# A change to a kernel

A Trainium2 kernel in raw Bass. Each change is traced through the code before it is run; then its result is given, and at the end why.

## The inputs

From the reference program:

~~~python
D_MODEL = 2048
BATCH = 1
SEQ = 256
DEPTH = 1
CONV_CH = 1024
CONV_K = 31
N_HEADS = 8
QK_NOPE = 128
QK_ROPE = 64
V_HEAD = 128
QK_HEAD = QK_NOPE + QK_ROPE
Q_LORA = 768
KV_LORA = 512
ATTN_CH = N_HEADS * V_HEAD
MIX_WIDTH = CONV_CH + ATTN_CH
IN_COLS = 2 * CONV_CH + Q_LORA + KV_LORA + QK_ROPE
ROPE_THETA = 10000.0
Q_BLOCK = 128
D_FF = ((8 * D_MODEL // 3 + 255) // 256) * 256
EPS = 1e-6
POOL_WIDTH = D_MODEL // 2
POOL_WINDOWS = (2, 4, 8, 16)
POOL_GROUP = POOL_WIDTH // len(POOL_WINDOWS)
LRU_WIDTH = D_MODEL // 2
LRU_HEADS = 8
LRU_HEAD_DIM = LRU_WIDTH // LRU_HEADS
CONV_WIDTH = 4
LRU_C = 8.0
MIX_WIDTH_2 = POOL_WIDTH + LRU_WIDTH
IN_PROJ_WIDTH = POOL_WIDTH + 2 * LRU_WIDTH
PEER_HEADS = 8
PEER_N_KEYS = 128
PEER_N_EXPERTS = PEER_N_KEYS * PEER_N_KEYS
PEER_D_KEY = 256
PEER_HALF = PEER_D_KEY // 2
PEER_TOPK = 16
PEER_CHUNK = 128
_drawn_inputs = setup_inputs
def setup_inputs(seed=0):
    out = dict(first_inputs(seed))
    for name, value in second_inputs(seed + 1).items():
        if name != "x":
            out[name + "_2"] = value
    return out
def setup_inputs(seed=0):
    import zlib
    import numpy as np
    out = dict(_drawn_inputs(seed))
    spreads = {}
    factors = {'conv_ln_b': 3.154,
     'norm1_g_2': 3.928,
     'pool_b_2': 7.617,
     'pool_scale_2': 18.987,
     'conv_b_2': 12.506,
     'gate_a_b_2': 64.0,
     'gate_x_b_2': 50.406,
     'norm2_g_2': 30.272,
     'norm_f_g_2': 7.851}
    for name, (base, spread) in spreads.items():
        noise = np.random.default_rng([zlib.crc32(name.encode()), seed]).standard_normal(out[name].shape)
        drawn = base * np.exp(spread * noise) if base else spread * noise
        out[name] = __import__('jax').numpy.asarray(drawn.astype(out[name].dtype))
    for name, factor in factors.items():
        out[name] = (out[name] * factor).astype(out[name].dtype)
    return out
~~~

## The kernel

This version passes the check below. Parts that the changes do not touch are left out, as marked.

~~~python
from contextlib import ExitStack
import numpy as np
import concourse.bass as bass
from concourse import mybir
ALU = mybir.AluOpType
ACT = mybir.ActivationFunctionType
AX = mybir.AxisListType
F32 = mybir.dt.float32
F32R = mybir.dt.float32r
I32 = mybir.dt.int32
U32 = mybir.dt.uint32
P = 128
S = 256
TT = S // P
D = 2048
DT = D // P
CONV_CH = 1024
CT = CONV_CH // P
CONV_K = 31
HEADS = 8
NOPE, ROPE, VH = 128, 64, 128
QK = NOPE + ROPE
QLT = 768 // P
KVT = 512 // P
DFF = 5632
FT = DFF // P
EPS = 1e-6
# ... lines 28 to 36 left out
TOPK = 16
HSLOTS = TT * TOPK
# ... lines 39 to 44 left out
KU = 8
CG = 256
HCH = 16
CHUNKS = [(c, min(HCH, FT - c)) for c in range(0, FT, HCH)]
def unit_plan():
# ... lines 50 to 54 left out
    unit, piece, plain, free = {}, {}, {}, []
    n_piece = n_plain = 0
    for name, n, split in seq:
        unit[name], piece[name], plain[name] = len(free), n_piece, n_plain
        for _ in range(n):
# ... lines 60 to 62 left out
            else:
                n_plain += 1
# ... lines 65 to 71 stand in the diff
LATE = ("ffn", "n1", "n2")
SPLITS = {"in1": 0, "out1": 1, "ffn": 2, "in2": 3, "out2": 4}
# ... lines 74 to 81 left out
def param_columns():
    at, col = {}, 0
# ... lines 84 to 88 left out
def build(nc, A, out):
    PC, NPARAM = param_columns()
    n_param_dmas = sum(len(t) for t in PARAM_TILES)
    with ExitStack() as ctx:
        def sem(name):
            return ctx.enter_context(nc.semaphore(name))
# ... lines 95 to 101 left out
        def sb(name, region, start, shape, dt=F32):
            return nc.alloc_sbuf_tensor_at(name, shape, dt, offset=place[region] + 4 * start)
# ... lines 104 to 106 left out
        xhi = sb("xhi", "xhi", 0, [P, DT, S], F32R)
        xlo = sb("xlo", "xlo", 0, [P, DT, S], F32R)
        res = sb("res", "res", 0, [P, DT, S])
        tmp = sb("tmp", "tmp", 0, [P, DT, S])
        mix = sb("mix", "mix", 0, [P, DT, S])
        r_at = [0]
        def keep(name, shape, dt=F32):
            n = int(np.prod(shape[1:]))
            t = sb(name, "rest", r_at[0], shape, dt)
            r_at[0] += -(-n // 8) * 8
            assert r_at[0] <= 4736
            return t
        par = keep("par", [P, NPARAM])
        ident = keep("ident", [P, P])
        ones = keep("ones", [P, P])
        rotT = keep("rotT", [ROPE, ROPE])
        mask = keep("mask", [P, 3, P])
        meansq = keep("meansq", [P, S])
# ... lines 125 to 130 stand in the diff
        idx_r = keep("idx_r", [P, GR], I32)
        w_r = keep("w_r", [P, HSLOTS])
        gate = keep("gate", [P, SLOTS])
        expert = keep("expert", [P, SLOTS], I32)
        dots = keep("dots", [P, SLOTS])
        sq_sum = keep("sq_sum", [P, 2, S])
        sq_r = keep("sq_r", [P, 2, 2, S])
# ... lines 138 to 143 stand in the diff
        kv_lat = sb("kv_lat", "arena", 5872, [P, KVT, S])
        k_raw = sb("k_raw", "arena", 6896, [P, S])
# ... lines 146 to 176 left out
        row = [sb(f"row{n}", ("res", "xlo")[n // 2], n % 2 * D, [P, D]) for n in range(GR)]
# ... lines 178 to 188 left out
        cposf = sb("cposf", "xhi", 3904, [P, 2, TT, TOPK])
        gain_f = sb("gain_f", "raw", 0, [P, D])
# ... lines 191 to 197 stand in the diff
        w_hi = sem("w_hi")
        w_lo = sem("w_lo")
        piece_used = sem("piece_used")
        plain_used = sem("plain_used")
        x_hi = sem("x_hi")
        x_lo = sem("x_lo")
        const_ready = sem("const_ready")
# ... lines 205 to 210 stand in the diff
        norm_sum = sem("norm_sum")
        norm_inv = sem("norm_inv")
        norm_rstd = sem("norm_rstd")
        norm_out = sem("norm_out")
        in1_ready = sem("in1_ready")
        u_ready = sem("u_ready")
        conv_step = sem("conv_step")
        mean_sum = sem("mean_sum")
        centred = sem("centred")
# ... lines 220 to 222 left out
        freq_done = sem("freq_done")
        trig_arg = sem("trig_arg")
# ... lines 225 to 229 left out
        s_max = sem("s_max")
        exp_ready = sem("exp_ready")
        prob_ready = sem("prob_ready")
        pT_done = sem("pT_done")
# ... lines 234 to 240 stand in the diff
        z_scaled = sem("z_scaled")
        z_hi = sem("z_hi")
# ... lines 243 to 247 left out
        res1_ready = sem("res1_ready")
# ... lines 249 to 253 left out
        res2_ready = sem("res2_ready")
# ... lines 255 to 298 left out
        def tiles_before(n):
            return sum(k for m, k in NORMS[:n] if m not in LATE)
        def two_tiles(a, g, i=None):
            return a[:, 2 * g:2 * g + 2, :] if i is None else a[:, bass.ds(i * 4 + 2 * g, 2), :]
        def col(name, t=0, n=1):
            return par[:, PC[name] + t:PC[name] + t + n]
# ... lines 305 to 312 left out
        IN1_COLS = [c for j in range(4) for c in (j * CG, CONV_CH + j * CG)] + [2 * CONV_CH + j * CG for j in range(5)]
        IN2_COLS = [CONV_CH + j * CG for j in range(4)] + [j * CG for j in range(4)] + [2 * CONV_CH + j * CG for j in range(4)]
        block = ctx.enter_context(nc.Block())
# ... lines 316 to 322 stand in the diff
                split, count = FREE[unit - RING]
                s = w_lo if split else plain_used
                if i is None:
                    sp.wait_ge(s, count)
                else:
                    sp.wait_ge(s, i * step + (count - step))
            def split_unit(unit, src, k=KU):
                dst = raw[:, unit % RING, 0:k * CG].rearrange("p (k c) -> p k c", k=k)
                sp.dma_start(dst, src).then_inc(slot_full[unit % RING], 16)
            def block_of(w, k0, k, cols, c=CG):
                return w[0, k0 * P:(k0 + k) * P, cols:cols + c].rearrange("(k p) c -> p k c", p=P)
            def group(unit, w, cols):
                for half in range(2):
                    slot_free(unit + half)
                    split_unit(unit + half, block_of(w, half * KU, KU, cols))
            def groups(unit, n, parts):
# ... lines 339 to 343 left out
                with sp.Fori(1, n) as i:
                    for j, (w, cols, step, k0, k) in enumerate(parts):
                        for half in range(2):
                            u = unit + 2 * j + half
# ... lines 348 to 355 stand in the diff
                    if name == "conv_w_lo":
                        src = A["conv_w"][0, 0:16, :]
                    elif name == "conv_w_hi":
                        src = A["conv_w"][0, 16:CONV_K, :]
                    else:
                        src = A[name][0]
                        if len(src.shape) == 1:
                            src = src.rearrange("(a n) -> a n", a=1)
# ... lines 364 to 369 stand in the diff
            u = UNIT0["kraw"]
            slot_free(u)
            c = 2 * CONV_CH + (QLT + KVT) * P
            sp.dma_start(plain(u, DT, ROPE), block_of(A["w_in"], 0, DT, c, ROPE)).then_inc(slot_full[u % RING], 16)
            for hd in range(HEADS):
                u = UNIT0["uq"] + hd
                slot_free(u)
                sp.dma_start(plain(u, QLT, QK), block_of(A["w_uq"], 0, QLT, hd * QK, QK)).then_inc(slot_full[u % RING], 16)
            for n in range(HEADS // 2):
# ... lines 379 to 381 left out
                sp.dma_start(plain(u, KVT, c), block_of(A["w_ukv"], 0, KVT, n * c, c)).then_inc(slot_full[u % RING], 16)
# ... lines 383 to 413 left out
        def _(pool):
            steps = [0]
            def link(ins):
                steps[0] += 1
                ins.then_inc(const_step, 1)
                pool.wait_ge(const_step, steps[0])
# ... lines 420 to 460 left out
            for n, table in enumerate(("peer_u_2", "peer_v_2")):
                with pool.Fori(0, PH) as hd:
                    for j in range(HSLOTS):
                        done = n * SLOTS + j
                        if n == 0 and j % TOPK == 0:
                            pool.wait_ge(sel_ready, hd * TT + (j // TOPK + 1))
# ... lines 467 to 474 left out
                                                     bass.IndirectOffsetOnAxis(ap=idx_r[:, j % GR:j % GR + 1], axis=0))\
                            .then_inc(row_full[j % GR], 16)
# ... lines 477 to 499 stand in the diff
                    pe.wait_ge(norm_inv, n)
                for t in range(tiles):
                    if t % 4 == 0:
                        pe.wait_ge(norm_sq, sq_count(n, t // 4))
                    last = mm(pnorm, ones[:], sq[:, t, :], start=(t == 0), stop=(t == tiles - 1))
                last.then_inc(norm_sum, 1)
            def wide_total(name):
                n = NI[name]
                pe.wait_ge(norm_inv, n)
# ... lines 509 to 515 stand in the diff
                    for f in range(2):
                        n = piece + 2 * half + f
# ... lines 518 to 523 stand in the diff
                        for t in range(k):
                            last = mm(banks[f][:, 0:S], wlo[:, n % 4, t, :], xh[:, half * k + t, :], start=False,
                                      stop=(half == 1 and t == k - 1))
                        last.then_inc(piece_used, 1)
            PAIRS = (pl[0:2], pl[2:4])
            def layer(piece, turns, ready, done=0, first=0, **k):
                with pe.Fori(first, turns) as i:
                    for j in range(2):
                        pe.wait_ge(ready, i * 2 + (done + j + 1))
# ... lines 533 to 542 stand in the diff
            pe.wait_ge(slot_full[u % RING], landed(u))
            pe.wait_ge(in1_ready, 14)
# ... lines 545 to 549 left out
            pe.wait_ge(norm_out, tiles_before(NI["q"] + 1))
            pe.wait_ge(in1_ready, 16)
            for hd in range(HEADS):
# ... lines 553 to 558 left out
                for t in range(QLT):
                    mm(pl[n][:, at:at + S], w[:, t, 0:NOPE], q_lat[:, t, :], start=(t == 0), stop=(t == QLT - 1))
# ... lines 561 to 566 stand in the diff
                u = UNIT0["ukv"] + n
# ... lines 568 to 574 left out
                for tt in range(TT):
                    for t in range(KVT):
# ... lines 577 to 591 stand in the diff
                    pe.wait_ge(s_ready, hd - 1)
                for qt, at, n in ((0, 0, P), (1, P, S)):
                    q = slice(qt * P, (qt + 1) * P)
                    mm(pl[hd % 2][:, at:at + n], q_nope[:, hd, q], k_nope[:, hd, 0:n], start=True, stop=False)
                    last = mm(pl[hd % 2][:, at:at + n], q_pe[0:ROPE, hd, q], k_pe[0:ROPE, 0:n], start=False, stop=True)
                last.then_inc(s_done, 1)
# ... lines 598 to 608 stand in the diff
                    pe.wait_ge(pT_ready, hd - 1)
# ... lines 610 to 615 stand in the diff
                v = slice(hd * VH, (hd + 1) * VH)
# ... lines 617 to 627 stand in the diff
                    k = pairs + 1
# ... lines 629 to 636 stand in the diff
                        pe.wait_ge(down_ready, 2 + 8 * c)
                    group(PIECE0[f"gu{c}"] + 4, PAIRS[1], i=i, step=8)
# ... lines 639 to 643 left out
                pe.wait_ge(gate_scaled, pairs + 1)
# ... lines 645 to 654 stand in the diff
            for n in range(2):
# ... lines 656 to 709 left out
            for n in range(PH):
# ... lines 711 to 715 left out
                if n == 0:
# ... lines 717 to 719 left out
                    for m in range(8):
                        t, f4 = m // 4, m % 4
# ... lines 722 to 729 left out
        def _(act):
            activation = nc.scalar.activation
            def copy(o, i):
                return nc.scalar.activation(o, i, ACT.Copy)
            def four(bank):
                return bank[:].rearrange("p (a b) -> p a b", a=4)
            def two(bank):
                return bank[:].rearrange("p (a b) -> p a b", a=2)
            def norm_squares(n, src, sq):
                tiles = NORMS[n][1]
                for t in range(0, tiles, 4):
                    e = min(t + 4, tiles)
                    activation(sq[:, t:e, :], src[:, t:e, :], ACT.Square).then_inc(norm_sq, 1)
            def norm_root(n):
                act.wait_ge(norm_inv, n + 1)
                if n:
                    act.wait_ge(norm_out, tiles_before(n))
                activation(rstd[:], invms[:], ACT.Sqrt).then_inc(norm_rstd, 1)
            def weights_hi(unit, piece, k=KU, i=None, step=0):
                for half in range(2):
                    u = unit + half
                    act.wait_ge(slot_full[u % RING], landed(u) if i is None else i * (2 * step) + landed(u))
                    w = raw[:, u % RING, 0:k * CG].rearrange("p (k f c) -> p k f c", k=k, f=2)
                    for f in range(2):
                        n = piece + 2 * half + f
# ... lines 755 to 784 stand in the diff
                a, b = PAIRS[g % 2]
# ... lines 786 to 797 left out
                activation(dst[:, 1, :], b[:, 0:S], fn).then_inc(in1_ready, 1)
            PAIRS = (pl[0:2], pl[2:4])
# ... lines 800 to 805 stand in the diff
            act.wait_ge(in1_ready, 15)
            norm_squares(NI["q"], q_lat, tmp)
# ... lines 808 to 810 left out
            for n in range(HEADS // 2):
                act.wait_ge(plain_used, PLAIN0["uq"] + 2 * n + 2)
# ... lines 813 to 832 stand in the diff
            act.wait_ge(conv_silu, CT)
            norm_squares(NI["conv"], mix, conv_a)
# ... lines 835 to 837 left out
            def exponentials(hd):
                b = hd % 2 * 512
                act.wait_ge(s_max, hd + 1)
# ... lines 841 to 843 left out
                activation(prob[:, b:b + P], score[:, b:b + P], ACT.Exp, bias=small[:, m:m + 1],
# ... lines 845 to 862 stand in the diff
            norm_root(NI["attn"])
            act.wait_ge(norm_out, tiles_before(NI["attn"] + 1))
            for t in range(0, DT, 4):
                copy(xhi[:, t:t + 4, :], mix[:, t:t + 4, :]).then_inc(x_hi, 1)
            def layer(name, turns, ready, dst, sq):
                u, n = UNIT0[name], PIECE0[name]
                act.sem_inc(ready, 2)
                def out(g, i=None):
                    act.wait_ge(piece_used, n + 4 * (g + 1) if i is None else i * 8 + (n + 4 * (g + 1)))
                    for a, fn, done in ((sq, ACT.Square, norm_sq), (dst, ACT.Copy, ready)):
                        for f in range(2):
                            t = 2 * g + f
                            d = a[:, t, :] if i is None else a[:, bass.ds(i * 4 + t, 1), :].rearrange("p a b -> p (a b)")
                            last = activation(d, PAIRS[g % 2][f][:, 0:S], fn)
                        last.then_inc(done, 1)
                weights_hi(u + 2, n + 4)
                out(0)
                with act.Fori(1, turns) as i:
                    weights_hi(u, n, i=i, step=8)
                    out(-1, i)
                    weights_hi(u + 2, n + 4, i=i, step=8)
                    out(0, i)
                out(2 * turns - 1)
# ... lines 886 to 892 stand in the diff
                def gate_out(i=None):
                    act.wait_ge(gate_scaled, pairs + 2 if i is None else i + (pairs + 2))
                    activation(silu[:], silu[:], ACT.Silu).then_inc(silu_ready, 1)
                def hidden_hi(at, i=None):
                    act.wait_ge(mul_ready, pairs + at + 2 if i is None else i + (pairs + at + 2))
                    d = hhi[:, 2 * at:2 * at + 2, :] if i is None else hhi[:, bass.ds(i * 2 + 2 * at, 2), :]
                    copy(d, hid[:]).then_inc(hid_hi, 1)
# ... lines 900 to 911 left out
                def down_squares(g, i=None):
                    if c + 1 < len(CHUNKS):
                        return
                    act.wait_ge(down_ready, 3 + 8 * c + g if i is None else i * 2 + (3 + 8 * c + g))
                    activation(two_tiles(mix, g, i), two_tiles(tmp, g, i), ACT.Square).then_inc(norm_sq, 1)
# ... lines 917 to 924 left out
                after = f"gu{c + 1}" if c + 1 < len(CHUNKS) else "in2a"
# ... lines 926 to 932 stand in the diff
                name, j = ("in2a", g) if g < 8 else ("in2b", g - 8)
# ... lines 934 to 942 left out
            act.wait_ge(x_lo, 4 * (SPLITS["in2"] + 1))
# ... lines 944 to 1029 left out
        def _(dve):
            V = nc.vector
            steps = [0]
            def link(ins):
                steps[0] += 1
                ins.then_inc(dve_step, 1)
                dve.wait_ge(dve_step, steps[0])
# ... lines 1037 to 1043 left out
            def norm_finish(n, src, gain, dst, d):
                norm_scale(n, d)
                for t in range(NORMS[n][1]):
                    V.scalar_tensor_tensor(dst[:, t, :], src[:, t, :], col(gain, t), rstd[:], ALU.mult, ALU.mult)\
                        .then_inc(norm_out, 1)
            def weights_lo(unit, piece, k=KU, i=None, step=0, between=None):
                for half in range(2):
                    u = unit + half
                    w = raw[:, u % RING, 0:k * CG].rearrange("p (k f c) -> p k f c", k=k, f=2)
                    for f in range(2):
                        n = piece + 2 * half + f
                        dve.wait_ge(w_hi, n + 1 if i is None else i * step + (n + 1))
                        V.tensor_tensor(wlo[:, n % 4, 0:k, :], w[:, :, f, :], whi[:, n % 4, 0:k, :].bitcast(F32), ALU.subtract)\
                            .then_inc(w_lo, 1)
                        if between:
                            between()
            def input_lo(name, src):
                for t in range(0, DT, 4):
                    dve.wait_ge(x_hi, 4 * SPLITS[name] + t // 4 + 1)
                    V.tensor_tensor(xlo[:, t:t + 4, :], src[:, t:t + 4, :], xhi[:, t:t + 4, :].bitcast(F32), ALU.subtract)\
                        .then_inc(x_lo, 1)
            TURN = 2 * np.pi
            T1 = 6.28125
            T2 = float(np.float32(np.round((TURN - T1) * 2.0 ** 21) / 2.0 ** 21))
            T3 = float(np.float32(TURN - T1 - T2))
            MAGIC = 1.5 * 2.0 ** 23
# ... lines 1070 to 1090 stand in the diff
            def add_taps(n):
                for k, c in taps[n_taps[0]:n_taps[0] + n]:
# ... lines 1093 to 1095 left out
                    else:
                        dve.wait_ge(conv_step, n_taps[0] - 1)
                        ins = V.scalar_tensor_tensor(conv_a[:, c, :], u, conv_tap(k, c), conv_a[:, c, :], ALU.mult, ALU.add)
                    ins.then_inc(conv_step, 1)
                    n_taps[0] += 1
            for g in range(1, len(IN1_COLS)):
                weights_lo(UNIT0["in1"] + 2 * g, PIECE0["in1"] + 4 * g, between=lambda: add_taps(4))
                if g % 2 == 0 and g <= 8:
                    j = g // 2 - 1
                    dve.wait_ge(in1_ready, 2 + g)
                    V.tensor_tensor(conv_u[:, 2 * j:2 * j + 2, CPAD:], conv_a[:, 2 * j:2 * j + 2, :], sig[:, j % 2], ALU.mult)\
# ... lines 1107 to 1112 stand in the diff
            dve.wait_ge(mean_sum, 1)
            link(V.tensor_scalar(mean_b[:], pg[2][:, 0:S], 1.0 / CONV_CH, None, ALU.mult))
            for c in range(CT):
                V.tensor_tensor(conv_a[:, c, :], conv_a[:, c, :], mean_b[:], ALU.subtract).then_inc(centred, 1)
            dve.wait_ge(centred, CT)
# ... lines 1118 to 1132 left out
            dve.wait_ge(const_ready, 7)
            def head_scores(hd):
                b = hd % 2 * 512
                m = 40 + hd % 2 * 4
                dve.wait_ge(s_done, hd + 1)
                if hd >= 2:
                    dve.wait_ge(exp_ready, 2 * (hd - 1))
                V.scalar_tensor_tensor(score[:, b:b + 3 * P], pl[hd % 2][:, 0:3 * P], SCALE,
                                       mask[:].rearrange("p a b -> p (a b)"), ALU.mult, ALU.add).then_inc(s_ready, 1)
                dve.wait_ge(s_ready, hd + 1)
                V.tensor_reduce(small[:, 48:49], score[:, b:b + P], AX.X, ALU.max)
# ... lines 1144 to 1155 stand in the diff
                dve.wait_ge(exp_ready, 2 * hd + 2)
                link(V.reciprocal(small[:, r:r + 2], small[:, m:m + 2]))
# ... lines 1158 to 1163 stand in the diff
            def layer(name, turns):
                u, n = UNIT0[name], PIECE0[name]
                weights_lo(u + 2, n + 4)
# ... lines 1167 to 1192 stand in the diff
            both = rstd[:].unsqueeze(1).broadcast_to([P, 2, S])
            pairs = 0
            for c, (t0, n) in enumerate(CHUNKS):
                u, pc = UNIT0[f"gu{c}"], PIECE0[f"gu{c}"]
                def scale_gates(i=None):
                    k = pairs + 1
                    dve.wait_ge(piece_used, pc + 4 if i is None else i * 8 + (pc + 4))
                    dve.wait_ge(mul_ready, k if i is None else i + k)
# ... lines 1201 to 1237 left out
                def down_out(g, i=None):
                    dve.wait_ge(piece_used, pd + 4 * (g + 1) if i is None else i * 8 + (pd + 4 * (g + 1)))
                    for f in range(2):
                        t = 2 * g + f
                        d = tmp[:, t, :] if i is None else tmp[:, bass.ds(i * 4 + t, 1), :].rearrange("p a b -> p (a b)")
                        bank = pl[2 * (g % 2) + f][:, 0:S]
# ... lines 1244 to 1252 left out
                pairs += n // 2
                if c + 1 < len(CHUNKS):
# ... lines 1255 to 1262 stand in the diff
            V.memset(l_x[:, :, 0:LPAD], 0.0)
            for g, w in enumerate(POOL_WINDOWS):
# ... lines 1265 to 1271 left out
            def in2_out(g):
                dve.wait_ge(piece_used, PIECE0["in2a"] + 4 * (g + 1))
# ... lines 1274 to 1298 left out
            def short_conv(c):
                dve.wait_ge(in2_ready, 2 + c // 2 + 1)
                for k in range(LCONV):
                    src, wk = l_x[:, c, k:k + S], col("conv_w_2", k * 8 + c)
# ... lines 1303 to 1310 left out
            def pool_group(g):
                w = POOL_WINDOWS[g]
                dve.wait_ge(in2_ready, 2 + 4 + g + 1)
                for f in (2 * g, 2 * g + 1):
                    cur, other, step = p_u[:, f, :], win[:], 1
# ... lines 1316 to 1532 left out
~~~

## The check

Each version is built for the chip and then run in the instruction-level simulator with its race detector on. The run must end, and the outputs must be finite and agree with the reference within bounds. A version can fail by a data race, a semaphore race, a deadlock, NaN or inf, wrong values, a read of memory that it has not written, or a refusal by the build. The simulator fills memory that was never written with NaN and refuses most reads of bytes that still belong to an earlier tile.

## Change 1, to the kernel above

~~~diff
--- before.py
+++ after.py
@@ -65,7 +65,7 @@
                 free.append((False, n_plain))
     return unit, piece, plain, free
 UNIT0, PIECE0, PLAIN0, FREE = unit_plan()
-NORMS = (("pre", 16), ("q", QLT), ("kv", KVT), ("ln", CT), ("conv", CT), ("attn", 8), ("post", 16),
+NORMS = (("q", QLT), ("kv", KVT), ("ln", CT), ("conv", CT), ("attn", 8), ("post", 16),
          ("ffn", 16), ("postf", 16), ("n1", 16), ("n2", 16))
 NI = {name: n for n, (name, _) in enumerate(NORMS)}
 WIDE = ("post", "ffn", "postf", "n1", "n2")
@@ -125,6 +125,7 @@
         invms = keep("invms", [P, S])
         rstd = keep("rstd", [P, S])
         small = keep("small", [P, 64])
+        x_stat = keep("x_stat", [P, 6])
         halfpi = keep("halfpi", [P, 1])
         iota16 = keep("iota16", [P, TOPK])
         dot_r = keep("dot_r", [P, DOTS])
@@ -138,6 +139,8 @@
         CPAD = CONV_K - 1
         prow = sb("prow", "tmp", 0, [P, len(PARAM_TILES), P])
         xin = sb("xin", "mix", 0, [P, TT, D])
+        xn = sb("xn", "arena", 0, [P, TT, D])
+        xsq = sb("xsq", "xlo", 0, [P, TT, D])
         conv_a = sb("conv_a", "arena", 0, [P, CT, S])
         conv_u = sb("conv_u", "arena", 2048, [P, CT, CPAD + S])
         q_lat = sb("q_lat", "arena", 4336, [P, QLT, S])
@@ -191,7 +194,7 @@
         pl = [ctx.enter_context(nc.psum_tensor(f"pl{n}", [P, 512], F32)) for n in range(4)]
         pg = [ctx.enter_context(nc.psum_tensor(f"pg{n}", [P, 512], F32)) for n in range(4)]
         pnorm = pg[3][:, 0:S]
-        x_in = sem("x_in")
+        x_in = [sem(f"x_in{t}") for t in range(TT)]
         par_in = sem("par_in")
         pos_in = sem("pos_in")
         slot_full = [sem(f"slot_full{n}") for n in range(RING)]
@@ -205,6 +208,12 @@
         par_T = sem("par_T")
         par_ready = sem("par_ready")
         x_T = sem("x_T")
+        x_sq = sem("x_sq")
+        x_inv = sem("x_inv")
+        x_rstd = sem("x_rstd")
+        x_norm = sem("x_norm")
+        xn_T = sem("xn_T")
+        xn_ready = sem("xn_ready")
         res_ready = sem("res_ready")
         norm_sq = sem("norm_sq")
         sq_added = sem("sq_added")
@@ -234,7 +243,6 @@
         pT_ready = sem("pT_ready")
         o_done = sem("o_done")
         o_ready = sem("o_ready")
-        x_scaled = sem("x_scaled")
         gate_scaled = sem("gate_scaled")
         silu_scaled = sem("silu_scaled")
         gelu_ready = sem("gelu_ready")
@@ -316,7 +324,7 @@
         @block.sync
         def _(sp):
             for t in range(TT):
-                sp.dma_start(xin[:, t, :], A["x"][0, t * P:(t + 1) * P, :]).then_inc(x_in, 16)
+                sp.dma_start(xin[:, t, :], A["x"][0, t * P:(t + 1) * P, :]).then_inc(x_in[t], 16)
             def slot_free(unit, i=None, step=0):
                 if unit < RING:
                     return
@@ -348,8 +356,6 @@
                             slot_free(u + RING, i, 8)
                             src = w[0, (k0 + half * k) * P:(k0 + (half + 1) * k) * P, bass.ds(i * step + cols, CG)]
                             split_unit(u, src.rearrange("(k p) c -> p k c", p=P), k)
-            for n in range(2):
-                group(UNIT0["in1"] + 2 * n, A["w_in"], IN1_COLS[n])
             for t, tile in enumerate(PARAM_TILES):
                 r = 0
                 for name, rows in tile:
@@ -364,6 +370,8 @@
                     flat = src.rearrange("a n -> (a n)").rearrange("(r c) -> r c", c=P)
                     sp.dma_start(prow[r:r + rows, t, :], flat).then_inc(par_in, 16)
                     r += rows
+            for n in range(2):
+                group(UNIT0["in1"] + 2 * n, A["w_in"], IN1_COLS[n])
             sp.dma_start(angle[:].bitcast(I32), A["positions"].broadcast_to([P, S])).then_inc(pos_in, 16)
             for n in range(2, len(IN1_COLS)):
                 group(UNIT0["in1"] + 2 * n, A["w_in"], IN1_COLS[n])
@@ -477,23 +485,30 @@
         @block.tensor
         def _(pe):
             mm = nc.tensor.matmul
-            pe.wait_ge(const_ready, 4)
+            pe.wait_ge(const_ready, 2)
+            def x_tiles(src, t, f4, bank):
+                for f in range(4):
+                    c = (f4 * 4 + f) * P
+                    last = nc.tensor.transpose(bank[:, f * P:(f + 1) * P], src[:, t, c:c + P], ident[:])
+                return last
+            for n in range(8):
+                t, f4 = n // 4, n % 4
+                pe.wait_ge(x_in[t], 16)
+                if n >= 3:
+                    pe.wait_ge(res_ready, n - 2)
+                x_tiles(xin, t, f4, pg[n % 3]).then_inc(x_T, 1)
             pe.wait_ge(par_in, 16 * n_param_dmas)
             for t, tile in enumerate(PARAM_TILES):
                 rows = sum(r for _, r in tile)
                 c = PC[tile[0][0]]
                 last = nc.tensor.transpose(pl[0][:, c:c + rows], prow[0:rows, t, :], ident[0:rows, 0:rows])
             last.then_inc(par_T, 1)
-            mm(pl[1][0:ROPE, 0:1], small[0:1, 0:ROPE], ones[0:1, 0:1], start=True, stop=True).then_inc(freq_done, 1)
-            pe.wait_ge(x_in, 16 * TT)
-            banks = [pg[0], pg[1], pg[2], pl[2], pl[3], pg[0], pg[1], pg[2]]
-            for n, (t, f4) in enumerate((t, f4) for t in range(TT) for f4 in range(4)):
-                if n >= 5:
-                    pe.wait_ge(res_ready, n - 4)
-                for f in range(4):
-                    c = (f4 * 4 + f) * P
-                    last = nc.tensor.transpose(banks[n][:, f * P:(f + 1) * P], xin[:, t, c:c + P], ident[:])
-                last.then_inc(x_T, 1)
+            for n in range(8):
+                t, f4 = n // 4, n % 4
+                pe.wait_ge(x_norm, t + 1)
+                if n >= 3:
+                    pe.wait_ge(xn_ready, n - 2)
+                x_tiles(xn, t, f4, pl[1 + n % 3]).then_inc(xn_T, 1)
             def norm_total(n, sq):
                 tiles = NORMS[n][1]
                 if n:
@@ -509,7 +524,7 @@
                 pe.wait_ge(sq_added, 7 * (WIDE.index(name) + 1))
                 mm(pnorm, ones[:], sq_sum[:, 0, :], start=True, stop=False)
                 mm(pnorm, ones[:], sq_sum[:, 1, :], start=False, stop=True).then_inc(norm_sum, 1)
-            def group(piece, banks, xh=xhi, xl=xlo, k=KU, i=None, step=0, rest=None):
+            def group(piece, banks, xh=xhi, xl=xlo, k=KU, i=None, step=0, rest=None, arriving=None):
                 for half in range(2):
                     if half and rest:
                         pe.wait_ge(*rest)
@@ -518,6 +533,8 @@
                         pe.wait_ge(w_hi, n + 1 if i is None else i * step + (n + 1))
                         for t in range(k):
                             w, x = whi[:, n % 4, t, :], half * k + t
+                            if arriving and f == 0 and t % 4 == 0:
+                                pe.wait_ge(x_lo, 4 * SPLITS[arriving] + x // 4 + 1)
                             mm(banks[f][:, 0:S], w, xh[:, x, :], start=(half == 0 and t == 0), stop=False)
                             mm(banks[f][:, 0:S], w, xl[:, x, :], start=False, stop=False)
                         pe.wait_ge(w_lo, n + 1 if i is None else i * step + (n + 1))
@@ -533,10 +550,14 @@
                         group(piece + 4 * j, PAIRS[j], i=i, step=8, **k)
             def inputs(name):
                 pe.wait_ge(x_lo, 4 * (SPLITS[name] + 1))
-            norm_total(NI["pre"], tmp)
-            inputs("in1")
-            pe.wait_ge(par_ready, 2)
-            layer(PIECE0["in1"], 6, in1_ready)
+            pe.wait_ge(par_ready, 1)
+            pe.wait_ge(xn_ready, 8)
+            for j in range(2):
+                pe.wait_ge(in1_ready, j + 1)
+                group(PIECE0["in1"] + 4 * j, PAIRS[j], arriving="in1")
+            pe.wait_ge(const_ready, 4)
+            mm(pg[0][0:ROPE, 0:1], small[0:1, 0:ROPE], ones[0:1, 0:1], start=True, stop=True).then_inc(freq_done, 1)
+            layer(PIECE0["in1"], 6, in1_ready, first=1)
             pe.wait_ge(in1_ready, 13)
             group(PIECE0["in1"] + 48, PAIRS[0])
             u = UNIT0["kraw"]
@@ -561,6 +582,10 @@
                 for t in range(QLT):
                     last = mm(pg[n % 2][0:ROPE, at:at + S], w[:, t, NOPE:QK], q_lat[:, t, :], start=(t == 0), stop=(t == QLT - 1))
                 last.then_inc(plain_used, 1)
+            pe.wait_ge(conv_step, CONV_K * CT)
+            for t in range(CT):
+                last = mm(pg[2][:, 0:S], ones[:], conv_a[:, t, :], start=(t == 0), stop=(t == CT - 1))
+            last.then_inc(mean_sum, 1)
             pe.wait_ge(norm_out, tiles_before(NI["kv"] + 1))
             pe.wait_ge(q_ready, HEADS)
             for n in range(HEADS // 2):
@@ -577,15 +602,12 @@
                         last = mm(pg[tt][:, n % 2 * S:(n % 2 + 1) * S], kv_lat[:, t, tt * P:(tt + 1) * P],
                                   w[:, t, :, NOPE:NOPE + VH], start=(t == 0), stop=(t == KVT - 1))
                 last.then_inc(plain_used, 1)
+                if n == 1:
+                    norm_total(NI["ln"], tmp[:, 0:8, :])
             pe.wait_ge(kv_ready, 8)
             for n in range(4):
                 mm(pl[n][0:ROPE, :], rotT[:], q_pe[0:ROPE, 2 * n:2 * n + 2, :], start=True, stop=True)
             mm(pg[0][0:ROPE, 0:S], rotT[:], k_raw[0:ROPE, :], start=True, stop=True).then_inc(rot_done, 1)
-            pe.wait_ge(conv_step, CONV_K * CT)
-            for t in range(CT):
-                last = mm(pg[2][:, 0:S], ones[:], conv_a[:, t, :], start=(t == 0), stop=(t == CT - 1))
-            last.then_inc(mean_sum, 1)
-            norm_total(NI["ln"], tmp[:, 0:8, :])
             pe.wait_ge(roped, 1)
             def scores(hd):
                 if hd >= 2:
@@ -598,11 +620,8 @@
             prob = tmp[:, 8:12, :].rearrange("p a b -> p (a b)")
             probT = tmp[:, 12:16, :].rearrange("p a b -> p (a b)")
             scores(0)
+            scores(1)
             for hd in range(HEADS):
-                if hd + 1 < HEADS:
-                    scores(hd + 1)
-                if hd == 1:
-                    norm_total(NI["conv"], conv_a)
                 b = hd % 2 * 512
                 pe.wait_ge(prob_ready, hd + 1)
                 if hd >= 2:
@@ -610,6 +629,8 @@
                 for n in range(3):
                     last = nc.tensor.transpose(pl[2 + hd % 2][:, n * P:(n + 1) * P], prob[:, b + n * P:b + (n + 1) * P], ident[:])
                 last.then_inc(pT_done, 1)
+                if hd + 2 < HEADS:
+                    scores(hd + 2)
                 pe.wait_ge(pT_ready, hd + 1)
                 if hd >= 2:
                     pe.wait_ge(o_ready, hd - 1)
@@ -617,11 +638,12 @@
                 mm(pg[1 + hd % 2][:, 0:S], v_tok[:, 0, v], probT[:, b:b + S], start=True, stop=False, skip_group_check=True)
                 mm(pg[1 + hd % 2][:, P:S], v_tok[:, 1, v], probT[:, b + S:b + S + P], start=False, stop=True,
                    skip_group_check=True).then_inc(o_done, 1)
+                if hd == 1:
+                    norm_total(NI["conv"], conv_a)
             norm_total(NI["attn"], tmp)
             inputs("out1")
             layer(PIECE0["out1"], 4, out1_ready)
             wide_total("post")
-            inputs("ffn")
             pairs = 0
             for c, (t0, n) in enumerate(CHUNKS):
                 def gates_ups(i=None):
@@ -629,8 +651,9 @@
                     pe.wait_ge(gate_scaled, k if i is None else i + k)
                     if c:
                         pe.wait_ge(down_ready, 1 + 8 * c)
-                    group(PIECE0[f"gu{c}"], PAIRS[0], i=i, step=8)
-                    if c == 0 and i is None:
+                    first = c == 0 and i is None
+                    group(PIECE0[f"gu{c}"], PAIRS[0], i=i, step=8, arriving="ffn" if first else None)
+                    if first:
                         wide_total("ffn")
                     pe.wait_ge(mul_ready, k if i is None else i + k)
                     if c:
@@ -645,10 +668,9 @@
                 pe.wait_ge(hid_lo, pairs - n // 4 + 1)
                 layer(PIECE0[f"down{c}"], 4, down_ready, 8 * c, xh=hhi, xl=hlo, k=n // 2, rest=(hid_lo, pairs + 1))
             wide_total("postf")
-            inputs("in2")
             for j in range(2):
                 pe.wait_ge(in2_ready, j + 1)
-                group(PIECE0["in2a"] + 4 * j, PAIRS[j])
+                group(PIECE0["in2a"] + 4 * j, PAIRS[j], arriving="in2")
                 if j == 0:
                     wide_total("n1")
             layer(PIECE0["in2a"], 4, in2_ready, first=1)
@@ -755,30 +777,30 @@
                         if n >= 4:
                             act.wait_ge(piece_used, n - 3 if i is None else i * step + (n - 3))
                         copy(whi[:, n % 4, 0:k, :], w[:, :, f, :]).then_inc(w_hi, 1)
-            def input_hi(norm, scaled=None):
-                for t in range(0, DT, 4):
-                    if scaled is None:
-                        act.wait_ge(norm_out, tiles_before(NI[norm]) + t + 4)
-                    else:
-                        act.wait_ge(x_scaled, scaled + t + 4)
-                    copy(xhi[:, t:t + 4, :], mix[:, t:t + 4, :]).then_inc(x_hi, 1)
-                    if scaled is not None:
-                        for k in (t, t + 2):
-                            activation(tmp[:, k:k + 2, :], res[:, k:k + 2, :], ACT.Square).then_inc(norm_sq, 1)
+            def input_hi(ready, gain):
+                for t4 in range(0, DT, 4):
+                    act.wait_ge(ready, t4 // 4 + 1)
+                    for t in range(t4, t4 + 4):
+                        last = activation(xhi[:, t, :], res[:, t, :], ACT.Copy, scale=col(gain, t))
+                    last.then_inc(x_hi, 1)
+                    for t in (t4, t4 + 2):
+                        activation(tmp[:, t:t + 2, :], res[:, t:t + 2, :], ACT.Square).then_inc(norm_sq, 1)
+            for t in range(TT):
+                act.wait_ge(x_in[t], 16)
+                activation(xsq[:, t, :], xin[:, t, :], ACT.Square, accum_out=x_stat[:, t:t + 1]).then_inc(x_sq, 1)
+                for f4 in range(4):
+                    n = 4 * t + f4
+                    act.wait_ge(x_T, n + 1)
+                    copy(res[:, f4 * 4:f4 * 4 + 4, t * P:(t + 1) * P], four(pg[n % 3])).then_inc(res_ready, 1)
+                    if f4 == 1:
+                        act.wait_ge(x_inv, t + 1)
+                        activation(x_stat[:, 4 + t:5 + t], x_stat[:, 2 + t:3 + t], ACT.Sqrt).then_inc(x_rstd, 1)
             act.wait_ge(par_T, 1)
             copy(par[:], pl[0][:, 0:NPARAM]).then_inc(par_ready, 1)
-            act.wait_ge(freq_done, 1)
-            copy(small[0:ROPE, 32:33], pl[1][0:ROPE, 0:1]).then_inc(par_ready, 1)
-            banks = [pg[0], pg[1], pg[2], pl[2], pl[3], pg[0], pg[1], pg[2]]
-            for n in range(8):
-                act.wait_ge(x_T, n + 1)
-                t, f4 = n // 4, n % 4
-                copy(res[:, f4 * 4:f4 * 4 + 4, t * P:(t + 1) * P], four(banks[n])).then_inc(res_ready, 1)
-            act.wait_ge(res_ready, 8)
-            norm_squares(NI["pre"], res, tmp)
             weights_hi(UNIT0["in1"], PIECE0["in1"])
-            norm_root(NI["pre"])
-            input_hi("pre")
+            for t in range(0, DT, 4):
+                act.wait_ge(xn_ready, 4 + t // 4 + 1)
+                copy(xhi[:, t:t + 4, :], mix[:, t:t + 4, :]).then_inc(x_hi, 1)
             act.sem_inc(in1_ready, 2)
             def in1_out(g):
                 act.wait_ge(piece_used, PIECE0["in1"] + 4 * (g + 1))
@@ -800,6 +822,9 @@
             for g in range(1, len(IN1_COLS)):
                 weights_hi(UNIT0["in1"] + 2 * g, PIECE0["in1"] + 4 * g)
                 in1_out(g - 1)
+                if g == 2:
+                    act.wait_ge(freq_done, 1)
+                    copy(small[0:ROPE, 32:33], pg[0][0:ROPE, 0:1]).then_inc(par_ready, 1)
             in1_out(len(IN1_COLS) - 1)
             act.wait_ge(plain_used, PLAIN0["kraw"] + 1)
             copy(k_raw[0:ROPE, :], pl[2][0:ROPE, 0:S]).then_inc(in1_ready, 1)
@@ -813,20 +838,21 @@
                 copy(q_nope[:, 2 * n:2 * n + 2, :], two(pl[n])).then_inc(q_ready, 1)
                 copy(q_pe[0:ROPE, 2 * n:2 * n + 2, :], pg[n % 2][0:ROPE, :].rearrange("p (a b) -> p a b", a=2))\
                     .then_inc(q_ready, 1)
+            act.wait_ge(centred, CT)
+            act.wait_ge(norm_sum, NI["kv"] + 1)
+            norm_squares(NI["ln"], conv_a, tmp)
             for n in range(HEADS // 2):
+                if n == 2:
+                    norm_root(NI["ln"])
                 act.wait_ge(plain_used, PLAIN0["ukv"] + n + 1)
                 copy(k_nope[:, 2 * n:2 * n + 2, :], two(pl[n])).then_inc(kv_ready, 1)
                 if n % 2:
                     for a in range(2):
                         copy(v_tok[:, a, n // 2 * 512:(n // 2 + 1) * 512], pg[a][:]).then_inc(kv_ready, 1)
-            act.wait_ge(centred, CT)
-            act.wait_ge(norm_sum, NI["kv"] + 1)
-            norm_squares(NI["ln"], conv_a, tmp)
             act.wait_ge(const_ready, 7)
             act.wait_ge(trig_arg, 2)
             activation(sinT[0:ROPE, :], sinT[0:ROPE, :], ACT.Sin).then_inc(trig_ready, 1)
             activation(cosT[0:ROPE, :], cosT[0:ROPE, :], ACT.Sin, bias=halfpi[0:ROPE, :], scale=-1.0).then_inc(trig_ready, 1)
-            norm_root(NI["ln"])
             act.wait_ge(norm_out, tiles_before(NI["ln"] + 1))
             for c in range(CT):
                 activation(mix[:, c, :], conv_a[:, c, :], ACT.Silu, bias=col("conv_ln_b", c)).then_inc(conv_silu, 1)
@@ -845,18 +871,22 @@
                            accum_out=small[:, m + 2:m + 3]).then_inc(exp_ready, 1)
                 activation(prob[:, b + P:b + 3 * P], score[:, b + P:b + 3 * P], ACT.Exp, bias=small[:, m + 1:m + 2],
                            accum_out=small[:, m + 3:m + 4]).then_inc(exp_ready, 1)
+            def outputs(hd):
+                act.wait_ge(o_done, hd + 1)
+                copy(mix[:, 8 + hd, :], pg[1 + hd % 2][:, 0:S]).then_inc(o_ready, 1)
             exponentials(0)
             for hd in range(HEADS):
                 if hd + 1 < HEADS:
                     exponentials(hd + 1)
-                if hd == 1:
-                    norm_root(NI["conv"])
                 act.wait_ge(pT_done, hd + 1)
                 if hd >= 2:
                     act.wait_ge(o_done, hd - 1)
                 copy(probT[:, hd % 2 * 512:hd % 2 * 512 + 3 * P], pl[2 + hd % 2][:, 0:3 * P]).then_inc(pT_ready, 1)
-                act.wait_ge(o_done, hd + 1)
-                copy(mix[:, 8 + hd, :], pg[1 + hd % 2][:, 0:S]).then_inc(o_ready, 1)
+                if hd:
+                    outputs(hd - 1)
+                if hd == 1:
+                    norm_root(NI["conv"])
+            outputs(HEADS - 1)
             act.wait_ge(o_ready, HEADS)
             norm_squares(NI["attn"], mix[:, 8:16, :], tmp)
             weights_hi(UNIT0["out1"], PIECE0["out1"])
@@ -886,7 +916,7 @@
             layer("out1", 4, out1_ready, tmp, mix)
             weights_hi(UNIT0["gu0"], PIECE0["gu0"])
             norm_root(NI["post"])
-            input_hi("ffn", 0)
+            input_hi(res1_ready, "pre_ffn_norm")
             pairs = 0
             for c, (t0, n) in enumerate(CHUNKS):
                 u, pc = UNIT0[f"gu{c}"], PIECE0[f"gu{c}"]
@@ -926,7 +956,7 @@
                 weights_hi(UNIT0[after], PIECE0[after])
                 down_squares(7)
             norm_root(NI["postf"])
-            input_hi("n1", 16)
+            input_hi(res2_ready, "norm1_g_2")
             act.wait_ge(lam_abs, 1)
             activation(small[:, 0:8], small[:, 0:8], ACT.Exp, scale=-1.0).then_inc(lam_exp, 1)
             def in2_hi(g):
@@ -1070,21 +1100,22 @@
             a_ = angle[0:ROPE, :]
             s_ = sinT[0:ROPE, :]
             c_ = cosT[0:ROPE, :]
-            dve.wait_ge(pos_in, 16)
-            dve.wait_ge(par_ready, 2)
-            link(V.tensor_copy(c_, a_.bitcast(I32)))
-            link(V.tensor_scalar(a_, c_, small[0:ROPE, 32:33], None, ALU.mult))
-            link(V.tensor_scalar(s_, a_, 1.0 / TURN, None, ALU.mult))
-            link(V.tensor_scalar(s_, s_, MAGIC, None, ALU.add))
-            link(V.tensor_scalar(s_, s_, MAGIC, None, ALU.subtract))
-            for part in (T1, T2, T3):
-                link(V.scalar_tensor_tensor(a_, s_, -part, a_, ALU.mult, ALU.add))
-            V.tensor_scalar(s_, a_, 3.1415925, -3.1415925, ALU.min, ALU.max).then_inc(trig_arg, 1)
-            V.scalar_tensor_tensor(c_, a_, -1.0, a_, ALU.mult, ALU.max).then_inc(trig_arg, 1)
+            for t in range(TT):
+                dve.wait_ge(x_sq, t + 1)
+                link(V.tensor_scalar(x_stat[:, 2 + t:3 + t], x_stat[:, t:t + 1], 1.0 / D, EPS, ALU.mult, ALU.add))
+                V.reciprocal(x_stat[:, 2 + t:3 + t], x_stat[:, 2 + t:3 + t]).then_inc(x_inv, 1)
+                dve.wait_ge(x_rstd, t + 1)
+                V.tensor_scalar(xn[:, t, :], xin[:, t, :], x_stat[:, 4 + t:5 + t], None, ALU.mult).then_inc(x_norm, 1)
+            weights_lo(UNIT0["in1"], PIECE0["in1"])
+            dve.wait_ge(par_ready, 1)
+            dve.wait_ge(x_T, 8)
+            dve.wait_ge(x_norm, TT)
+            for n in range(8):
+                t, f4 = n // 4, n % 4
+                dve.wait_ge(xn_T, n + 1)
+                V.tensor_tensor(mix[:, f4 * 4:f4 * 4 + 4, t * P:(t + 1) * P], pl[1 + n % 3][:].rearrange("p (a b) -> p a b", a=4),
+                                col("pre_mix_norm", f4 * 4, 4).unsqueeze(2).broadcast_to([P, 4, P]), ALU.mult).then_inc(xn_ready, 1)
             V.memset(conv_u[:, :, 0:CPAD], 0.0)
-            weights_lo(UNIT0["in1"], PIECE0["in1"])
-            dve.wait_ge(x_T, 8)
-            norm_finish(NI["pre"], res, "pre_mix_norm", mix, D)
             input_lo("in1", mix)
             taps = []
             n_taps = [0]
@@ -1107,6 +1138,17 @@
                         .then_inc(u_ready, 1)
                     dve.wait_ge(u_ready, j + 1)
                     taps += [(k, c) for k in range(CONV_K) for c in (2 * j, 2 * j + 1)]
+            dve.wait_ge(pos_in, 16)
+            dve.wait_ge(par_ready, 2)
+            link(V.tensor_copy(c_, a_.bitcast(I32)))
+            link(V.tensor_scalar(a_, c_, small[0:ROPE, 32:33], None, ALU.mult))
+            link(V.tensor_scalar(s_, a_, 1.0 / TURN, None, ALU.mult))
+            link(V.tensor_scalar(s_, s_, MAGIC, None, ALU.add))
+            link(V.tensor_scalar(s_, s_, MAGIC, None, ALU.subtract))
+            for part in (T1, T2, T3):
+                link(V.scalar_tensor_tensor(a_, s_, -part, a_, ALU.mult, ALU.add))
+            V.tensor_scalar(s_, a_, 3.1415925, -3.1415925, ALU.min, ALU.max).then_inc(trig_arg, 1)
+            V.scalar_tensor_tensor(c_, a_, -1.0, a_, ALU.mult, ALU.max).then_inc(trig_arg, 1)
             norm_finish(NI["q"], q_lat, "q_norm", q_lat, QLT * P)
             norm_finish(NI["kv"], kv_lat, "kv_norm", kv_lat, KVT * P)
             add_taps(len(taps))
@@ -1144,12 +1186,9 @@
                 link(V.tensor_reduce(small[:, 49:50], score[:, b + P:b + 3 * P], AX.X, ALU.max))
                 V.tensor_scalar(small[:, m:m + 2], small[:, 48:50], -1.0, None, ALU.mult).then_inc(s_max, 1)
             head_scores(0)
+            dve.wait_ge(s_max, 1)
+            head_scores(1)
             for hd in range(HEADS):
-                if hd + 1 < HEADS:
-                    dve.wait_ge(s_max, hd + 1)
-                    head_scores(hd + 1)
-                if hd == 1:
-                    norm_finish(NI["conv"], mix, "conv_out_norm", mix, CONV_CH)
                 b = hd % 2 * 512
                 m = 42 + hd % 2 * 4
                 r = 52 + hd % 2 * 2
@@ -1158,6 +1197,11 @@
                 link(V.tensor_scalar(prob[:, b:b + P], prob[:, b:b + P], small[:, r:r + 1], None, ALU.mult))
                 V.tensor_scalar(prob[:, b + P:b + 3 * P], prob[:, b + P:b + 3 * P], small[:, r + 1:r + 2], None, ALU.mult)\
                     .then_inc(prob_ready, 1)
+                if hd + 2 < HEADS:
+                    dve.wait_ge(s_max, hd + 2)
+                    head_scores(hd + 2)
+                if hd == 1:
+                    norm_finish(NI["conv"], mix, "conv_out_norm", mix, CONV_CH)
             weights_lo(UNIT0["out1"], PIECE0["out1"])
             norm_finish(NI["attn"], mix[:, 8:16, :], "attn_out_norm", mix[:, 8:16, :], HEADS * VH)
             input_lo("out1", mix)
@@ -1167,26 +1211,25 @@
                 with dve.Fori(1, turns) as i:
                     weights_lo(u, n, i=i, step=8)
                     weights_lo(u + 2, n + 4, i=i, step=8)
-            def residual(n, gain, ready, next_gain, scaled):
+            def residual(n, gain, ready, next_gain, name):
                 norm_scale(n, D)
-                for k in range(6):
+                for k in range(5):
                     if k < 4:
+                        f = slice(4 * k, 4 * k + 4)
                         for t in range(4 * k, 4 * k + 4):
                             V.scalar_tensor_tensor(tmp[:, t, :], tmp[:, t, :], col(gain, t), rstd[:], ALU.mult, ALU.mult)\
                                 .then_inc(norm_out, 1)
-                    if 1 <= k < 5:
-                        f = slice(4 * k - 4, 4 * k)
-                        dve.wait_ge(norm_out, tiles_before(n) + 4 * k)
+                        dve.wait_ge(norm_out, tiles_before(n) + 4 * k + 4)
                         V.tensor_tensor(res[:, f, :], res[:, f, :], tmp[:, f, :], ALU.add).then_inc(ready, 1)
-                    if k >= 2:
-                        dve.wait_ge(ready, k - 1)
-                        for t in range(4 * k - 8, 4 * k - 4):
-                            V.tensor_scalar(mix[:, t, :], res[:, t, :], col(next_gain, t), None, ALU.mult)\
-                                .then_inc(x_scaled, 1)
+                    if k:
+                        dve.wait_ge(x_hi, 4 * SPLITS[name] + k)
+                        for t in range(4 * k - 4, 4 * k):
+                            last = V.scalar_tensor_tensor(xlo[:, t, :], res[:, t, :], col(next_gain, t), xhi[:, t, :].bitcast(F32),
+                                                          ALU.mult, ALU.subtract)
+                        last.then_inc(x_lo, 1)
             layer("out1", 4)
             weights_lo(UNIT0["gu0"], PIECE0["gu0"])
-            residual(NI["post"], "post_mix_norm", res1_ready, "pre_ffn_norm", 0)
-            input_lo("ffn", mix)
+            residual(NI["post"], "post_mix_norm", res1_ready, "pre_ffn_norm", "ffn")
             dve.sem_inc(gate_scaled, 1)
             dve.sem_inc(mul_ready, 1)
             dve.sem_inc(down_ready, 2)
@@ -1255,8 +1298,7 @@
                     weights_lo(UNIT0[f"gu{c + 1}"], PIECE0[f"gu{c + 1}"])
                 down_out(7)
             weights_lo(UNIT0["in2a"], PIECE0["in2a"])
-            residual(NI["postf"], "post_ffn_norm", res2_ready, "norm1_g_2", 16)
-            input_lo("in2", mix)
+            residual(NI["postf"], "post_ffn_norm", res2_ready, "norm1_g_2", "in2")
             lam = col("lru_lambda_2", 0, 8)
             V.scalar_tensor_tensor(small[:, 0:8], lam, -1.0, lam, ALU.mult, ALU.max).then_inc(lam_abs, 1)
             V.memset(p_u[:, :, 0:WMAX], 0.0)
~~~

### Trace

1. Hunks in order.
   - NORMS drops "pre", which shifts every NI by one.
   - x_stat [P,6] is added to rest. xn goes at arena words 0..4096 and xsq over xlo.
   - x_in becomes one semaphore per token tile. x_sq, x_inv, x_rstd, x_norm, xn_T and xn_ready are new, and x_scaled goes.
   - Sync loads parameters before the first two in1 groups.
   - PE transposes x into pg[0..2], parameters into pl[0], and normalised x into pl[1..3].
   - `group` gains `arriving`. The frequency matmul moves to pg[0], and `layer` starts at first=1.
   - The convolution mean and the "ln" total move into and before the ukv loop.
   - Attention is reordered on PE, ACT and DVE.
   - `input_hi` reads res with a gain as scale. `residual` writes xlo itself.
   - The trig argument moves behind the in1 loop on DVE.

2. First input stage, as a question: can the engines block one another?
   - ACT t=0: x_in[0]≥16, Square with accum_out into x_stat column 0, x_sq=1. It copies n=0 and n=1, then waits x_inv≥1.
   - DVE waits x_sq≥1, runs the linked tensor_scalar, and the reciprocal gives x_inv=1. ACT Sqrt then gives x_rstd=1, and DVE writes xn[:,0], x_norm=1.
   - t=1 repeats with 2.
   - PE n=3 reuses pg[0] after res_ready≥1, n=5 reuses pg[2] after 3, and n=7 reuses pg[1] after 5. In each case that is exactly the copy of n-3.
   - No cycle appears. `link` covers the x_stat write before the reciprocal, and x_rstd covers the scalar read.

3. Overlays.
   - xin covers all of mix (2·2048 words). DVE writes mix in the xn_ready loop, and xin is read by PE, ACT and DVE. `dve.wait_ge(x_T, 8)`, the two x_sq waits and `dve.wait_ge(x_norm, TT)` close all three.
   - xsq covers xlo. The first xlo write is input_lo on DVE, which has already seen x_sq≥2.
   - xn covers conv_a (0..2048) and most of conv_u (2048..4336). The conv_u memset follows `dve.wait_ge(xn_T, n + 1)` with n=7, so all PE reads have finished. conv_a is first written by ACT after piece_used≥4, later still.
   - prow in tmp is read before par_T, and ACT passes par_T before any squares enter tmp.

4. PSUM after that.
   - xn transposes use pl[1+n%3]; n=3 waits xn_ready≥1 and n=7 waits 5, which is correct.
   - The first in1 group writes pl[0]/pl[1], after par_ready≥1 (ACT has read pl[0]) and xn_ready≥8 (DVE has read pl[1..3]).
   - The frequency matmul writes pg[0], last read by ACT copy n=6. The par copy comes later on ACT, whose queue the Trainium skill calls strict FIFO, and PE has waited for par_ready and for later w_hi counts.
   - The pnorm bank pg[3] has no early user, so dropping the norm_inv wait for n=0, now "q", leaves nothing unprotected.

5. Which const_ready count means ident is ready? PE now waits only 2. The Pool lines that build the constants are left out, so this is not decided here. `ones` and the frequency row are still behind `pe.wait_ge(const_ready, 4)`.

6. The in1 start.
   - DVE runs weights_lo for pieces 0..3, waiting w_hi 1..4. ACT issues these right after the par copy, with n<4 and so no piece_used wait.
   - ACT then waits xn_ready 5..8, where t=1 for that f4 means both halves of mix are present.
   - `arriving`: half 0, t=0 and 4 give x_lo≥1 and 2; half 1 gives x=8 and 12, hence 3 and 4. The f=1 passes and the wlo passes use the same or earlier tiles.
   - The later loop starts at i=1: ready 3 and 4, pieces 8 onward. This agrees with the initial sem_inc of 2.

7. Frequency and angle.
   - PE issues the matmul after pieces 0..7. ACT at g=2 needs piece_used for in1_out(1), then freq_done. PE needs nothing from ACT in between.
   - DVE waits par_ready≥2 only after the in1 loop.
   - The copy to small column 32 overlaps the row that PE reads, but freq_done orders it.
   - angle, sinT and cosT are placed in left-out lines. Their use has moved past the in1 stage, and whether they share words with buffers of that stage is not printed.

8. Mean and "ln".
   - PE waits conv_step 248 after uq. DVE reaches the last taps after norm_finish for q and kv. The q squares and total precede uq on PE; the kv total is in left-out lines.
   - ACT finishes its q copies, then waits centred, squares into tmp, copies ukv n=0 and 1, and at n=2 waits norm_inv for "ln".
   - PE supplies that total right after n=1. Could DVE instead be waiting for rot_done, which needs kv_ready 8 and so ACT n=2 and 3? That would be a cycle. The visible line before the gap is `dve.wait_ge(centred, CT)`, a wait fit for a read of conv_a, hence for the norm. The gap itself is not shown.
   - pg[2] is untouched by uq and ukv (they use pg[0] and pg[1]).

9. Attention.
   - hd=0: PE has scores 0 and 1 issued, waits prob_ready 1, transposes, then scores(2) waits s_ready≥1 for pl[0].
   - DVE after prob 0 runs head_scores(2): s_max≥2 protects columns 48:50, and exp_ready≥2 protects score and its negated maxima.
   - ACT at hd=0: exponentials(1), probT copy. At hd=1: exponentials(2) needs s_max 3, which DVE gives without the later total; probT, outputs(0) needs o_done 1.
   - PE at hd=2 waits o_ready≥1 before reusing pg[1]: outputs(0) already ran.
   - Norm "conv": PE totals after o_done 2. DVE reaches norm_finish after head_scores(3), whose scores(3) precedes that total on PE. ACT reaches norm_root after outputs(0). All three meet.
   - Last trip: hd=7 does outputs(6), then outputs(7), o_ready=8. No cycle.

10. Residual.
    - k=0: tiles 0..3, norm_out wait, add, ready=1. k=1: the next add, then x_hi≥4·2+1 for "ffn", writing xlo 0..3. k=4: x_hi≥12.
    - ACT waits ready 1..4, writes xhi with the same product, then squares over tmp tiles whose DVE reads are finished by ready.
    - The res read on DVE is ordered through ready and x_hi. xhi and xlo were last read by PE before the wide total, and norm_scale follows it. "in2" uses 13..16 in the same way.
    - A [P,1] fp32 scale on an ACTIVATE is legal: the Trainium skill allows per-partition pointer operands for scale. The product res·gain minus xhi is the same split as before, so values hold.

11. Space: x_stat adds 8 words to rest. NPARAM is not printed, so the total cannot be formed.

12. No printed line leads to a fault. The riskiest new access is xn over conv_a and conv_u, closed by the DVE wait on xn_T 8 before the memset and by piece_used for conv_a. What remains open is unseen: const_ready 2, the place of angle, the DVE order after centred, and the rest total. The forecast is a pass, with a deadlock or wrong values as the lesser possibilities.

Verdict before the run: it passes the check (chance of passing: 77 in 100).

### Result

The version passed the check.

## Why change 1 passed

A near version failed with a data race:

~~~text
RaceCondition: Single-core race (core 0)
WRITE(small_65) without proper synchronization with prior op WRITE(small_65) which is Pool instruction #45, but this WRITE is only synchronized with Pool instructions through #4.
Prior Instruction I-774 :  PL Memset out=[dt.float32@small_65_set+48:[[64, 1], [1, 1]]] mode=Const constant=1008981770 
Current Instruction I-6900 : ACT Activation wait:S[x_in0]>=16 out=[dt.float32@xsq_79_set:[[4096, 128], [1, 2048]], dt.float32@small_65_set+48:[[64, 128], [1, 1]]] in=[dt.float32@xin_77_set:[[4096, 128], [1, 2048]], 0, 1, 0] func=ActivationFunctionType.Square  update:S[x_sq]++1
~~~

From that version to this one:

~~~diff
--- before.py
+++ after.py
@@ -126,4 +126,5 @@
         rstd = keep("rstd", [P, S])
         small = keep("small", [P, 64])
+        x_stat = keep("x_stat", [P, 6])
         halfpi = keep("halfpi", [P, 1])
         iota16 = keep("iota16", [P, TOPK])
@@ -787,5 +788,5 @@
             for t in range(TT):
                 act.wait_ge(x_in[t], 16)
-                activation(xsq[:, t, :], xin[:, t, :], ACT.Square, accum_out=small[:, 48 + t:49 + t]).then_inc(x_sq, 1)
+                activation(xsq[:, t, :], xin[:, t, :], ACT.Square, accum_out=x_stat[:, t:t + 1]).then_inc(x_sq, 1)
                 for f4 in range(4):
                     n = 4 * t + f4
@@ -794,5 +795,5 @@
                     if f4 == 1:
                         act.wait_ge(x_inv, t + 1)
-                        activation(small[:, 52 + t:53 + t], small[:, 50 + t:51 + t], ACT.Sqrt).then_inc(x_rstd, 1)
+                        activation(x_stat[:, 4 + t:5 + t], x_stat[:, 2 + t:3 + t], ACT.Sqrt).then_inc(x_rstd, 1)
             act.wait_ge(par_T, 1)
             copy(par[:], pl[0][:, 0:NPARAM]).then_inc(par_ready, 1)
@@ -1102,8 +1103,8 @@
             for t in range(TT):
                 dve.wait_ge(x_sq, t + 1)
-                link(V.tensor_scalar(small[:, 50 + t:51 + t], small[:, 48 + t:49 + t], 1.0 / D, EPS, ALU.mult, ALU.add))
-                V.reciprocal(small[:, 50 + t:51 + t], small[:, 50 + t:51 + t]).then_inc(x_inv, 1)
+                link(V.tensor_scalar(x_stat[:, 2 + t:3 + t], x_stat[:, t:t + 1], 1.0 / D, EPS, ALU.mult, ALU.add))
+                V.reciprocal(x_stat[:, 2 + t:3 + t], x_stat[:, 2 + t:3 + t]).then_inc(x_inv, 1)
                 dve.wait_ge(x_rstd, t + 1)
-                V.tensor_scalar(xn[:, t, :], xin[:, t, :], small[:, 52 + t:53 + t], None, ALU.mult).then_inc(x_norm, 1)
+                V.tensor_scalar(xn[:, t, :], xin[:, t, :], x_stat[:, 4 + t:5 + t], None, ALU.mult).then_inc(x_norm, 1)
             weights_lo(UNIT0["in1"], PIECE0["in1"])
             dve.wait_ge(par_ready, 1)
~~~

The place most easily broken is where the new input statistics live. The first ACT instruction waits only for its own DMA, `act.wait_ge(x_in[t], 16)`, so whatever it writes must have no earlier writer that this wait fails to cover.

In the near version it wrote `accum_out=small[:, 48 + t:49 + t]`. The message names the pair: a Pool Memset at `small_65_set+48` with step 64 and count 1, so one partition, and the ACT Square writing `small_65_set+48` over 128 partitions. ACT was synchronised with Pool only through #4, while the memset is #45. The message reports that a write with no ordering to an earlier write of the same bytes is a race. The printed frequency matmul, which reads `small[0:1, 0:ROPE]`, makes it likely that this memset builds that row, whose columns include 48.

The passing version adds `x_stat = keep("x_stat", [P, 6])` and sends the accumulator output, the reciprocal and the Sqrt there. In the printed lines only ACT and DVE write x_stat: columns 0 and 1 by Square, 2 and 3 by DVE, 4 and 5 by Sqrt, ordered by `x_sq`, `link`, `x_inv` and `x_rstd`. The matmul that reads small still follows `pe.wait_ge(const_ready, 4)`.

On a chip. No chip run of this version is shown, and a pass in the simulator leaves that open.

The trace in hindsight. The forecast was right. Step 2 traced the x_stat chain, and its order holds, but it never asked why the statistics needed their own tile: small's first row still belongs to Pool when ACT starts. That is the risk the near run exposes, and the trace put the riskiest access at xn instead.

Step 10 holds where it says that DVE reads of the tmp tiles are finished by ready: `ready` counts the adds, and each add is the last DVE read of its tmp tiles.

Steps 5, 7, 8 and 11 rested on left-out lines: const_ready 2, the place of angle, DVE after centred, and the rest total. The pass settles these for the simulator and the build only.

To carry over. When a statistic is moved to the start of a kernel, check each byte it writes against earlier writers on other engines, such as a Pool setup write, and which wait on the new writer covers them.
